# A change to a kernel

A Trainium2 kernel in raw Bass. Each change is traced through the code before it is run; then its result is given, and at the end why.

## The inputs

From the reference program:

~~~python
D_MODEL = 1024
BATCH = 1
SEQ = 256
DEPTH = 2
HEAD_DIM = 64
ATT_HEADS = (D_MODEL // 2) // HEAD_DIM
ATT_WIDTH = ATT_HEADS * HEAD_DIM
DILATED_BRANCHES = ((128, 1), (512, 4), (2048, 16))
ATT_BLOCK = 128
CONV_WIDTH = D_MODEL // 4
CONV_K = 3
GLA_HEADS = 4
GLA_VAL_WIDTH = D_MODEL // 4
GLA_KEY_WIDTH = GLA_VAL_WIDTH // 2
GLA_DV = GLA_VAL_WIDTH // GLA_HEADS
GLA_DK = GLA_KEY_WIDTH // GLA_HEADS
GLA_GATE_RANK = 16
GLA_GATE_TAU = 16.0
GLA_CHUNK = 32
MIX_WIDTH = ATT_WIDTH + CONV_WIDTH + GLA_VAL_WIDTH
IN_WIDTHS = (ATT_WIDTH, ATT_WIDTH, ATT_WIDTH,
             CONV_WIDTH, CONV_WIDTH, CONV_WIDTH,
             GLA_KEY_WIDTH, GLA_KEY_WIDTH,
             GLA_VAL_WIDTH, GLA_VAL_WIDTH,
             GLA_GATE_RANK)
IN_TOTAL = sum(IN_WIDTHS)
D_FF_DENSE = 2816
N_EXPERTS = 8
TOP_K = 2
D_FF_EXPERT = 3584
ROPE_THETA = 10000.0
EPS = 1e-6
NEG = -1e30
kernel_name = "hybrid_dilated_conv_gla_moe_trunk"
_drawn_inputs = setup_inputs
def setup_inputs(seed: int = 0) -> dict:
    key = jax.random.key(seed)
    ks = jax.random.split(key, 20)
    n_dense = (DEPTH + 1) // 2
    n_moe = DEPTH // 2
    nrm = jax.random.normal
    f32 = jnp.float32
    return {
        "x": nrm(ks[0], (BATCH, SEQ, D_MODEL), f32),
        "mix_norm": 1.0 + 0.02 * nrm(ks[1], (DEPTH, D_MODEL), f32),
        "w_in": nrm(ks[2], (DEPTH, D_MODEL, IN_TOTAL), f32) * D_MODEL ** -0.5,
        "w_gate_lr": nrm(ks[3], (DEPTH, GLA_GATE_RANK, GLA_KEY_WIDTH), f32) * GLA_GATE_RANK ** -0.5,
        "b_gate_lr": 0.1 * nrm(ks[4], (DEPTH, GLA_KEY_WIDTH), f32),
        "conv_w": nrm(ks[5], (DEPTH, CONV_K, CONV_WIDTH), f32) * CONV_K ** -0.5,
        "gla_norm": 1.0 + 0.02 * nrm(ks[6], (DEPTH, GLA_VAL_WIDTH), f32),
        "w_out": nrm(ks[7], (DEPTH, MIX_WIDTH, D_MODEL), f32) * MIX_WIDTH ** -0.5,
        "ffn_norm": 1.0 + 0.02 * nrm(ks[8], (DEPTH, D_MODEL), f32),
        "dense_w_gate": nrm(ks[9], (n_dense, D_MODEL, D_FF_DENSE), f32) * D_MODEL ** -0.5,
        "dense_w_up": nrm(ks[10], (n_dense, D_MODEL, D_FF_DENSE), f32) * D_MODEL ** -0.5,
        "dense_w_down": nrm(ks[11], (n_dense, D_FF_DENSE, D_MODEL), f32) * D_FF_DENSE ** -0.5,
        "router": nrm(ks[12], (n_moe, D_MODEL, N_EXPERTS), f32) * D_MODEL ** -0.5,
        "exp_w_gate": nrm(ks[13], (n_moe, N_EXPERTS, D_MODEL, D_FF_EXPERT), f32) * D_MODEL ** -0.5,
        "exp_w_up": nrm(ks[14], (n_moe, N_EXPERTS, D_MODEL, D_FF_EXPERT), f32) * D_MODEL ** -0.5,
        "exp_w_down": nrm(ks[15], (n_moe, N_EXPERTS, D_FF_EXPERT, D_MODEL), f32) * D_FF_EXPERT ** -0.5,
        "final_norm": 1.0 + 0.02 * nrm(ks[16], (D_MODEL,), f32),
    }
def setup_inputs(seed=0):
    import zlib
    import numpy as np
    out = dict(_drawn_inputs(seed))
    spreads = {}
    factors = {'gla_norm': 3.219, 'final_norm': 2.866}
    for name, (base, spread) in spreads.items():
        noise = np.random.default_rng([zlib.crc32(name.encode()), seed]).standard_normal(out[name].shape)
        drawn = base * np.exp(spread * noise) if base else spread * noise
        out[name] = __import__('jax').numpy.asarray(drawn.astype(out[name].dtype))
    for name, factor in factors.items():
        out[name] = (out[name] * factor).astype(out[name].dtype)
    return out
~~~

## The kernel

This version passes the check below. Parts that the changes do not touch are left out, as marked.

~~~python
from contextlib import ExitStack
import numpy as np
import concourse.bass as bass
from concourse import mybir
F32 = mybir.dt.float32
F32R = mybir.dt.float32r
I32 = mybir.dt.int32
U32 = mybir.dt.uint32
U8 = mybir.dt.uint8
ALU = mybir.AluOpType
ACT = mybir.ActivationFunctionType
AX_X = mybir.AxisListType.X
P = 128
D = 1024
SEQ = 256
# ... lines 16 to 30 left out
N_EXP = 8
F_EXP = 3584
FB = 256
UNIT = 2048
RAW = 6
SPLIT = 3
MIX_UNITS = 16
DENSE_BLOCKS = F_DENSE // FB
EXP_BLOCKS = F_EXP // FB
DENSE_UNITS = 3 * DENSE_BLOCKS
EXP_UNITS = 3 * EXP_BLOCKS
PAIRS = EXP_BLOCKS // 2
BASE_MIX = (0, MIX_UNITS + DENSE_UNITS)
BASE_DENSE = MIX_UNITS
BASE_MOE = 2 * MIX_UNITS + DENSE_UNITS
# ... lines 46 to 56 left out
C_ID, C_TRI, C_ONES, C_STRI, C_IOTA = 0, 128, 256, 384, 512
# ... lines 58 to 89 left out
    for n, half in enumerate(LEVELS[1:]):
# ... lines 91 to 95 left out
def build(nc, x, stream, w_z, w_gate, conv_w, gla_gain, gains, router, gain_t, consts, masks, out):
    with ExitStack() as ctx:
        def sb(name, shape, dt=F32):
            return ctx.enter_context(nc.sbuf_tensor(name, shape, dt))
        def sem(name):
            return ctx.enter_context(nc.semaphore(name))
        ps = ctx.enter_context(nc.psum_tensor("ps", [P, 8, 512], F32))
# ... lines 103 to 121 left out
        gate_x = sb("gate_x", [P, 2, FB])
        act_x = sb("act_x", [P, 2, FB])
        aT_hi = sb("aT_hi", [P, 2, 2, P], F32R)
        aT_lo = sb("aT_lo", [P, 2, 2, P], F32R)
# ... lines 126 to 155 left out
        ident = cst[:, C_ID:C_ID + P]
# ... lines 157 to 196 left out
        g_qk = act_x[:, :, :]
        bcum = work[:, 768:1024]
        c_gate = gate_x[:, :, :]
# ... lines 200 to 220 left out
        in_x0, in_x1, in_gain0, in_ident, in_cst, in_mask, in_small, in_gain, in_wz = (
            sem(n) for n in ("in_x0", "in_x1", "in_gain0", "in_ident", "in_cst", "in_mask", "in_small", "in_gain", "in_wz"))
        first_in, first_hi, first_lo = sem("first_in"), sem("first_hi"), sem("first_lo")
        gain_ps = sem("gain_ps")
        landed = [sem(f"landed{i}") for i in range(RAW)]
        hi_done, lo_done, unit_used = sem("hi_done"), sem("lo_done"), sem("unit_used")
        dve_chain, act_chain, pool_chain = sem("dve_chain"), sem("act_chain"), sem("pool_chain")
        sq_act, hn_done, hnT_ps, hnT_hi, hnT_lo = (sem(n) for n in ("sq_act", "hn_done", "hnT_ps", "hnT_hi", "hnT_lo"))
        gain_used, first_tile, res_done = sem("gain_used"), sem("first_tile"), sem("res_done")
        wz_h, wz_l, zT_ps, zT_cp, zl_ps = (sem(n) for n in ("wz_h", "wz_l", "zT_ps", "zT_cp", "zl_ps"))
        zlog_done, loga_done, b_ps, b_cp = (sem(n) for n in ("zlog_done", "loga_done", "b_ps", "b_cp"))
        rope_mul, rope_add, qT_ps, kT_ps, qT_cp, kT_cp = (sem(n) for n in ("rope_mul", "rope_add", "qT_ps", "kT_ps", "qT_cp", "kT_cp"))
        v_cp, f_cp, t_cp = sem("v_cp"), sem("f_cp"), sem("t_cp")
        s_ps, s_max, s_exp, pT_ps, pT_cp, att_ps, att_norm, att_T, att_hi, att_lo = (
            sem(n) for n in ("s_ps", "s_max", "s_exp", "pT_ps", "pT_cp", "att_ps", "att_norm", "att_T", "att_hi", "att_lo"))
        conv_u, conv_g, conv_out, conv_hi, conv_lo = (sem(n) for n in ("conv_u", "conv_g", "conv_out", "conv_hi", "conv_lo"))
        dec_sub, dec_exp, qe_done, ke_done, lv_ps, lv_cp, o_ps, o_sq, o_done, oT_ps, oT_hi, oT_lo = (
            sem(n) for n in ("dec_sub", "dec_exp", "qe_done", "ke_done", "lv_ps", "lv_cp", "o_ps", "o_sq", "o_done",
                             "oT_ps", "oT_hi", "oT_lo"))
        class FfnSems:
            def __init__(self, name):
                self.gu_first = sem(f"{name}_gu_first")
                self.silu = sem(f"{name}_silu")
                self.mul = sem(f"{name}_mul")
                self.aT_ps = sem(f"{name}_aT_ps")
                self.aT_hi = sem(f"{name}_aT_hi")
                self.aT_lo = sem(f"{name}_aT_lo")
        fd, fm = FfnSems("dense"), FfnSems("moe")
        rt_g, rt_h, rt_l, lg_ps, lg_exp_in, lg_exp, chosen_done, pos_ps, total_ps, route_done, tok_h, tok_l = (
            sem(n) for n in ("rt_g", "rt_h", "rt_l", "lg_ps", "lg_exp_in", "lg_exp", "chosen_done", "pos_ps", "total_ps", "route_done", "tok_h", "tok_l"))
        place_done, dense_root = sem("place_done"), sem("dense_root")
        half_aT_ps, half_aT_hi, half_aT_lo = sem("half_aT_ps"), sem("half_aT_hi"), sem("half_aT_lo")
        half_tile, row_gain, row_root, row_ready = sem("half_tile"), sem("row_gain"), sem("row_root"), sem("row_ready")
        disp_done, ga_ps, ga_act, ga_dve, gaT_ps, ga_hi, ga_lo, slot_ps, slot_cp, y_hi, y_lo = (
            sem(n) for n in ("disp_done", "ga_ps", "ga_act", "ga_dve", "gaT_ps", "ga_hi", "ga_lo", "slot_ps", "slot_cp", "y_hi", "y_lo"))
        sc_ps, sc_add = sem("sc_ps"), sem("sc_add")
        tok_out, none_set, none_out, id_ps, id_cp, ga_in, y_done, y_out, row_done, fin_in = (
            sem(n) for n in ("tok_out", "none_set", "none_out", "id_ps", "id_cp", "ga_in", "y_done", "y_out", "row_done", "fin_in"))
        end_half, end_hi, end_lo, end_ps, over_done = (sem(n) for n in ("end_half", "end_hi", "end_lo", "end_ps", "over_done"))
        fin_dve, fin_act, hg_dve, hg_pool, root_done, out_sem = (
            sem(n) for n in ("fin_dve", "fin_act", "hg_dve", "hg_pool", "root_done", "out_sem"))
        end_w_hi, end_w_lo = sem("end_w_hi"), sem("end_w_lo")
        def load_unit(sp, n, d=0, row=None):
# ... lines 264 to 266 left out
            src = stream[row] if isinstance(row, int) else stream[bass.ds(row, 1)].rearrange("a p c -> (a p) c")
            sp.dma_start(raw[:, n % RAW, :], src).then_inc(landed[n % RAW], 16)
# ... lines 269 to 279 left out
        def lo_unit(dve, n, d=0):
            dve.wait_ge(hi_done, d * RAW + (n + 1))
            nc.vector.tensor_tensor(home(n, 1), raw[:, n % RAW, :], home(n, 0).bitcast(F32),
                                    ALU.subtract).then_inc(lo_done, 1)
        PASSES = ((0, 0), (1, 0), (0, 1))
        ALL_EXP = N_EXP * EXP_UNITS // RAW
        def w(n, part, a, b):
            return home(n, part)[:, a:b]
        def used(eng, n, d=0):
            eng.wait_ge(unit_used, d * RAW + n)
        block = ctx.enter_context(nc.Block())
        @block.sync
        def _(sp):
# ... lines 293 to 306 left out
            for n in range(BASE_MIX[1] - DENSE_UNITS % RAW, BASE_MOE):
                load_unit(sp, n)
            firsts, pair = (0, 1, 3, 4), (6, 7, 9, 10, 2, 5)
            for j, at in enumerate(firsts):
                load_unit(sp, BASE_MOE + j, row=BASE_MOE + at)
            with sp.Fori(0, N_EXP * PAIRS - 1) as i:
                for j, at in enumerate(pair):
                    load_unit(sp, BASE_MOE + 4 + j, i, row=i * RAW + (BASE_MOE + at))
# ... lines 315 to 330 left out
            with sp.If(n_over > 0):
                with sp.Fori(0, n_over) as k:
                    e = sp.value_load(over_i[0:1, bass.ds(k + 1, 1)], min_val=0, max_val=N_EXP - 1)
                    d = k * EXP_LAPS + ALL_EXP
                    for j, at in enumerate(firsts):
                        load_unit(sp, BASE_MOE + j, d, row=e * EXP_UNITS + (BASE_MOE + at))
                    with sp.Fori(0, PAIRS - 1) as i:
                        for j, at in enumerate(pair):
                            load_unit(sp, BASE_MOE + 4 + j, d + i, row=e * EXP_UNITS + i * RAW + (BASE_MOE + at))
                    for j, at in enumerate((-4, -1)):
                        load_unit(sp, BASE_MOE + EXP_UNITS - 2 + j, d, row=e * EXP_UNITS + (BASE_MOE + EXP_UNITS + at))
# ... lines 342 to 347 left out
        def _(pool):
# ... lines 349 to 421 left out
            pool.wait_ge(y_out, 16 * (N_EXP - 1))
# ... lines 423 to 432 left out
        def _(act):
# ... lines 434 to 438 left out
            def copy(dst, src, scale=1.0):
                return nc.scalar.activation(dst, src, ACT.Copy, scale=scale)
# ... lines 441 to 454 left out
            def norm_first():
# ... lines 456 to 460 left out
                copy(w_hi[:, 0, 0:UNIT // 2], raw[:, 0, 0:UNIT // 2]).then_inc(first_hi, 1)
                act.wait_ge(landed[0], 16)
                copy(w_hi[:, 0, UNIT // 2:UNIT], raw[:, 0, UNIT // 2:UNIT]).then_inc(hi_done, 1)
# ... lines 464 to 468 left out
            def mixer(L):
# ... lines 470 to 474 left out
                copy(wz_hi[:, :, :], wz[:, :, :]).then_inc(wz_h, 1)
# ... lines 476 to 483 left out
                copy(zT[0:2 * RANK, :], ps[0:2 * RANK, 7, 0:SEQ]).then_inc(zT_cp, 1)
# ... lines 485 to 491 left out
                if L == 0:
                    act.wait_ge(rt_g, 1)
                    copy(rt_hi[:, :, :], rt[:, :, :]).then_inc(rt_h, 1)
                act.wait_ge(qT_ps, L + 1)
                copy(qT[:, :, :], ps[:, 4:6, :].rearrange("p b (a t) -> p (b a) t", a=2), -HD ** -0.5).then_inc(qT_cp, 1)
                split(6)
                split(7)
                used(act, n0 + 6)
                copy(v_sb[:, :, :], ps[:, 0:2, :]).then_inc(v_cp, 1)
# ... lines 501 to 508 left out
                def probsT_copy(hd):
# ... lines 510 to 512 left out
                    copy(probsT[:, hd % 2, :], ps[:, 6, 0:3 * P]).then_inc(pT_cp, 1)
                def att_copy(g):
                    act.wait_ge(att_T, 2 * L + g + 1)
                    copy(mixT_hi[:, 2 * g:2 * g + 2, :], ps[:, 4 + g, :].rearrange("p (a t) -> p a t", a=2)).then_inc(att_hi, 1)
# ... lines 517 to 532 left out
                used(act, n0 + 8)
                copy(g_qk[:, 0, :], ps[:, 2, 0:SEQ], GK ** -0.5).then_inc(f_cp, 1)
                copy(g_qk[:, 1, :], ps[:, 2, SEQ:2 * SEQ]).then_inc(f_cp, 1)
                probsT_copy(5)
                probs_exp(7)
                copy(cc[:, :, :], ps[:, 3, :].rearrange("p (f t) -> p f t", f=2)).then_inc(f_cp, 1)
# ... lines 539 to 544 left out
                used(act, n0 + 10)
                copy(c_gate, ps[:, 1, :].rearrange("p (f t) -> p f t", f=2)).then_inc(conv_g, 1)
                split(12)
                split(13)
                used(act, n0 + 12)
                copy(gvo[:, :, :], ps[:, 2:4, :]).then_inc(t_cp, 1)
                split(14)
                act.wait_ge(conv_out, L + 1)
                copy(mixT_hi[:, 4:6, :], cy[:, :, :]).then_inc(conv_hi, 1)
                act.wait_ge(t_cp, 2 * L + 1)
                nc.scalar.activation(gvo[:, :, SEQ:2 * SEQ], gvo[:, :, SEQ:2 * SEQ], ACT.Silu).then_inc(t_cp, 1)
# ... lines 556 to 559 left out
                for f in range(2):
                    copy(mixT_hi[:, 6 + f, :], ps[:, 5 + f, 0:SEQ], gg[:, L, f:f + 1]).then_inc(oT_hi, 1)
            def ffn_block(S, tiles, B, par, n, d=0):
                for t in range(tiles):
                    s = t if tiles == 2 else par
                    if t < tiles - 1:
                        act.wait_ge(S.gu_first, B + 1)
                    else:
                        used(act, n, d)
                    nc.scalar.activation(gate_x[:, s, :], ps[:, 4 + s, 0:FB], ACT.Silu,
                                         scale=rs[:, t:t + 1] if tiles == 2 else 1.0).then_inc(S.silu, 1)
            def last_block(n):
                for t in range(TT):
                    if t == 0:
                        act.wait_ge(fd.gu_first, DENSE_BLOCKS)
                    else:
                        used(act, n)
                    nc.scalar.activation(gate_x[:, t, :], ps[:, 4 + t, 0:FB], ACT.Silu, scale=rs[:, t:t + 1]).then_inc(fd.silu, 1)
                    if t == 1:
                        hi_unit(act, END_UNIT + 2)
                    act.wait_ge(half_aT_ps, t + 1)
# ... lines 581 to 590 stand in the diff
            def gather_hi(e, q, bank=2):
                for g in range(2):
                    act.wait_ge(gaT_ps, e * 2 + (g + 1))
                    copy(xT_hi[:, 4 * g:4 * g + 4, q * P:(q + 1) * P],
                         ps[:, bank + g, :].rearrange("p (k s) -> p k s", k=4)).then_inc(ga_hi, 1)
            def y_copy(e, n, d):
                used(act, n, d)
                if e:
                    act.wait_ge(y_out, 16 * e)
                copy(y_sb, ps[:, 0:2, :].rearrange("p a d -> p (a d)")).then_inc(y_done, 1)
            def expert_out(k, n, d):
                used(act, n, d)
                act.wait_ge(slot_cp, 3 * (k + 2))
# ... lines 604 to 636 stand in the diff
            normed_hi(1, 0)
            squares(1, 0)
            hi_unit(act, n0 + 1)
            hi_unit(act, n0 + 2)
# ... lines 641 to 643 left out
            ffn_block(fd, 2, 0, 0, n0 + 2)
            hi_unit(act, n0 + 3)
            with act.Fori(0, (DENSE_BLOCKS - 1) // 2 - 1) as i:
                for p in range(2):
                    B = i * 2 + p
                    m = n0 + 4 + 3 * p
                    hi_unit(act, m, i)
                    ffn_aT(fd, 2, B, p)
                    hi_unit(act, m + 1, i)
                    ffn_block(fd, 2, B + 1, 0, m, i)
# ... lines 654 to 656 left out
            ffn_aT(fd, 2, DENSE_BLOCKS - 3, 0)
            hi_unit(act, m + 1)
            ffn_block(fd, 2, DENSE_BLOCKS - 2, 0, m)
# ... lines 660 to 662 left out
            ffn_aT(fd, 2, DENSE_BLOCKS - 2, 1)
# ... lines 664 to 666 left out
            def row_scale(t):
                act.wait_ge(row_gain, t + 1)
                act.wait_ge(row_root, t + 1)
                copy(hn[:, t, :], hn[:, t, :], rs[:, t:t + 1]).then_inc(row_ready, 1)
            squares(3, 0)
            normed_hi(3, 0)
            hi_unit(act, BASE_MOE)
# ... lines 674 to 678 left out
            hi_unit(act, BASE_MOE + 1)
            row_scale(1)
            hi_unit(act, BASE_MOE + 2)
# ... lines 682 to 687 left out
            for e in range(1, N_EXP - 1):
                expert(e, e % 2, e * EXP_LAPS, True, True)
            last = N_EXP - 1
# ... lines 691 to 695 left out
            copy(ys_hi[:, 0:512], ps[:, 0, :], w_slot[:, 0:1]).then_inc(end_hi, 1)
            used(act, ALL_UNITS)
            copy(ys_hi[:, 512:D], ps[:, 1, :], w_slot[:, 0:1]).then_inc(y_hi, 1)
# ... lines 699 to 702 left out
            copy(spare[:, 0, 0:512], hg[0], rs[:, 0:1]).then_inc(fin_act, 1)
            act.wait_ge(hg_dve, 1)
            copy(spare[:, 1, 512:D], hg[1], rs[:, 1:2]).then_inc(fin_act, 1)
            with act.If(n_over > 0):
                copy(tok_hi[:, :, :], hn[:, :, :]).then_inc(tok_h, 1)
                with act.Fori(0, n_over) as k:
                    e = k + N_EXP
                    d = k * EXP_LAPS + ALL_EXP
                    hi_unit(act, BASE_MOE, d)
                    hi_unit(act, BASE_MOE + 1, d)
                    gathered(k)
                    gather_hi(e, 0)
                    hi_unit(act, BASE_MOE + 2, d)
                    first_pair(e, d)
                    expert(e, 0, d, False, False)
                    expert_out(k, BASE_MOE + EXP_UNITS, d)
# ... lines 719 to 722 left out
        def _(dve):
# ... lines 724 to 728 left out
            def rsqrt_mean(src, n, width, y):
# ... lines 730 to 786 left out
            def normed_lo(i, t, halves=(0, 1)):
                for half in halves:
                    dve.wait_ge(hnT_hi, 4 * i + 2 * t + half + 1)
                    hi = xT_hi[:, 4 * half:4 * half + 4, t * P:(t + 1) * P].bitcast(F32)
                    nc.vector.tensor_tensor(xT_lo[:, 4 * half:4 * half + 4, t * P:(t + 1) * P],
                                            ps[:, 2 * t + half, :].rearrange("p (k q) -> p k q", k=4), hi,
                                            ALU.subtract).then_inc(hnT_lo, 1)
# ... lines 794 to 807 left out
            def norm_first():
# ... lines 809 to 811 left out
                nc.vector.tensor_tensor(w_lo[:, 0, 0:UNIT // 2], raw[:, 0, 0:UNIT // 2], w_hi[:, 0, 0:UNIT // 2].bitcast(F32),
                                        ALU.subtract).then_inc(first_lo, 1)
                normed_lo(0, 0, (0,))
                dve.wait_ge(hi_done, 1)
                nc.vector.tensor_tensor(w_lo[:, 0, UNIT // 2:UNIT], raw[:, 0, UNIT // 2:UNIT],
                                        w_hi[:, 0, UNIT // 2:UNIT].bitcast(F32), ALU.subtract).then_inc(lo_done, 1)
# ... lines 818 to 834 left out
            def mixer(L):
# ... lines 836 to 840 left out
                nc.vector.tensor_tensor(wz_lo[:, :, :], wz[:, :, :], wz_hi[:, :, :].bitcast(F32), ALU.subtract).then_inc(wz_l, 1)
# ... lines 842 to 868 left out
                nc.vector.scalar_tensor_tensor(out=log_a[:, :, :], in0=zl, scalar=0.0, in1=z_log[:, :, :], op0=ALU.min,
                                               op1=ALU.subtract).then_inc(loga_done, 1)
                split(5)
                split(6)
                if L == 0:
                    dve.wait_ge(rt_h, 1)
                    nc.vector.tensor_tensor(rt_lo[:, :, :], rt[:, :, :], rt_hi[:, :, :].bitcast(F32), ALU.subtract).then_inc(rt_l, 1)
# ... lines 876 to 905 left out
                def att_rest(g):
                    dve.wait_ge(att_hi, 2 * L + g + 1)
                    nc.vector.tensor_tensor(mixT_lo[:, 2 * g:2 * g + 2, :], ps[:, 4 + g, :].rearrange("p (a t) -> p a t", a=2),
                                            mixT_hi[:, 2 * g:2 * g + 2, :].bitcast(F32), ALU.subtract).then_inc(att_lo, 1)
                def level(n):
# ... lines 911 to 914 left out
                    if n == 0:
                        m = msk[:, 7, :].unsqueeze(1).unsqueeze(1).to_broadcast([P, GH, TT, P])
                        src = ps[:, 4:8, 0:SEQ].rearrange("p h (t q) -> p h t q", t=TT)
                        nc.vector.tensor_tensor(gat[:, :, :, :], src, m, ALU.mult).then_inc(lv_cp, 1)
                    elif n == 8:
                        nc.vector.tensor_copy(gax[:, :, :], ps[:, 4:8, at:at + P]).then_inc(lv_cp, 1)
                    else:
                        half = LEVELS[n]
                        src = ps[:, 4:8, at:at + P].rearrange("p h (i j) -> p h i j", j=half)
                        dst = gat[:, :, :, :].rearrange("p h t (i s j) -> p h (t i) s j", s=2, j=half)[:, :, :, 1, :]
                        m = msk[:, n - 1, :].rearrange("p (i j) -> p i j", j=half).unsqueeze(1).to_broadcast(
                            [P, GH, P // half, half])
                        nc.vector.copy_predicated(dst, m, src).then_inc(lv_cp, 1)
# ... lines 928 to 952 left out
                used(dve, n0 + 10)
# ... lines 954 to 965 left out
                nc.vector.tensor_tensor(mixT_lo[:, 4:6, :], cy, mixT_hi[:, 4:6, :].bitcast(F32), ALU.subtract).then_inc(conv_lo, 1)
# ... lines 967 to 975 left out
                for f in range(2):
                    dve.wait_ge(oT_hi, 2 * L + f + 1)
                    nc.vector.scalar_tensor_tensor(out=mixT_lo[:, 6 + f, :], in0=ps[:, 5 + f, 0:SEQ],
                                                   scalar=gg[:, L, f:f + 1], in1=mixT_hi[:, 6 + f, :].bitcast(F32),
# ... lines 980 to 991 stand in the diff
            def last_block():
                for t in range(TT):
                    dve.wait_ge(fd.silu, (DENSE_BLOCKS - 1) * TT + t + 1)
                    scaled_up(t).then_inc(fd.mul, 1)
                    lo_unit(dve, END_UNIT + 1 + t)
                    dve.wait_ge(half_aT_hi, t + 1)
                    nc.vector.tensor_tensor(end_aT_lo[:, t, :, :], ps[:, 6, t * FB:(t + 1) * FB].rearrange("p (f q) -> p f q", f=2),
# ... lines 999 to 1011 stand in the diff
                    ins = nc.vector.tensor_scalar(disp[:, t, :], iota, 128.0 if over else 0.0, s, ALU.add, ALU.is_equal)
                ins.then_inc(disp_done, 1)
            def token_ids(e):
# ... lines 1015 to 1023 left out
            def gather_lo(e, q, halves=(0, 1), bank=2):
                for g in halves:
                    dve.wait_ge(ga_hi, e * 2 + (g + 1))
                    nc.vector.tensor_tensor(xT_lo[:, 4 * g:4 * g + 4, q * P:(q + 1) * P],
                                            ps[:, bank + g, :].rearrange("p (k s) -> p k s", k=4),
                                            xT_hi[:, 4 * g:4 * g + 4, q * P:(q + 1) * P].bitcast(F32),
                                            ALU.subtract).then_inc(ga_lo, 1)
# ... lines 1031 to 1036 left out
            def expert_out(k):
                dve.wait_ge(y_hi, k + 2)
                nc.vector.scalar_tensor_tensor(out=ys_lo[:, :], in0=ps[:, 0:2, :].rearrange("p a d -> p (a d)"),
                                               scalar=w_slot[:, 0:1], in1=ys_hi[:, :].bitcast(F32), op0=ALU.mult,
                                               op1=ALU.subtract).then_inc(y_lo, 1)
            def scatter_add(k, t):
                dve.wait_ge(sc_ps, k * 2 + (t + 3))
                for half in range(2):
                    ins = nc.vector.tensor_tensor(h[:, t, half * 512:(half + 1) * 512], h[:, t, half * 512:(half + 1) * 512],
                                                  ps[:, 2 + half, :], ALU.add)
# ... lines 1047 to 1059 stand in the diff
                        gather_lo(e + 1, 1 - q, (p - 4,))
                    if p in (2, 3, 4, 5) and not follow and k is None:
# ... lines 1062 to 1068 stand in the diff
                        rows()
                    if p == 2 and follow:
                        token_ids(e + 1)
# ... lines 1072 to 1089 stand in the diff
            lo_unit(dve, n0)
            normed_lo(1, 0)
            lo_unit(dve, n0 + 1)
            residual_gain(1, 1, n0)
# ... lines 1094 to 1099 left out
            ffn_block(fd, 2, 0, 0, n0 + 2)
            lo_unit(dve, n0 + 3)
            with dve.Fori(0, (DENSE_BLOCKS - 1) // 2 - 1) as i:
                for p in range(2):
                    B = i * 2 + p
                    m = n0 + 4 + 3 * p
                    lo_unit(dve, m, i)
                    ffn_aT(fd, 2, B, p)
                    lo_unit(dve, m + 1, i)
                    ffn_block(fd, 2, B + 1, 0, m, i)
# ... lines 1110 to 1112 left out
            ffn_aT(fd, 2, DENSE_BLOCKS - 3, 0)
            lo_unit(dve, m + 1)
            ffn_block(fd, 2, DENSE_BLOCKS - 2, 0, m)
# ... lines 1116 to 1118 left out
            ffn_aT(fd, 2, DENSE_BLOCKS - 2, 1)
# ... lines 1120 to 1123 left out
            def two_best(t):
                dve.wait_ge(lg_ps, t + 1)
                link(nc.vector.tensor_copy(lg[:, t, :], ps[:, 7 - t, N_EXP:2 * N_EXP]))
                link(nc.vector.tensor_tensor(lg[:, t, :], ps[:, 7 - t, 0:N_EXP], lg[:, t, :], ALU.add))
                link(nc.vector.max(mx8[:, t, :], lg[:, t, :]))
                ins = nc.vector.max_index(ix8[:, t, :], mx8[:, t, :], lg[:, t, :])
                nc.vector.tensor_tensor(tw[:, t, 0:1], mx8[:, t, 1:2], mx8[:, t, 0:1], ALU.subtract).then_inc(lg_exp_in, 1)
                link(ins)
                link(nc.vector.tensor_tensor(tops[:, :, t, :], iota8.unsqueeze(1).to_broadcast([P, 2, N_EXP]),
                                             ix8[:, t, 0:2].unsqueeze(2).to_broadcast([P, 2, N_EXP]), ALU.is_equal))
                nc.vector.tensor_tensor(chosen[:, t, :], top1[:, t, :], top2[:, t, :], ALU.add).then_inc(chosen_done, 1)
            def place(t):
                dve.wait_ge(chosen_done, t + 1)
                dve.wait_ge(pos_ps, t + 1)
                link(nc.vector.scalar_tensor_tensor(out=slot[:, t, :], in0=ps[:, 4 + t, 0:N_EXP], scalar=1.0, in1=chosen[:, t, :],
# ... lines 1139 to 1177 left out
            def lo_half(n, half):
                c = slice(half * UNIT // 2, (half + 1) * UNIT // 2)
                dve.wait_ge(hi_done, n + 1)
                ins = nc.vector.tensor_tensor(home(n, 1)[:, c], raw[:, n % RAW, c], home(n, 0)[:, c].bitcast(F32), ALU.subtract)
# ... lines 1182 to 1211 left out
            for half in range(2):
# ... lines 1213 to 1217 left out
                nc.vector.scalar_tensor_tensor(out=ys_lo[:, c], in0=ps[:, half, :], scalar=w_slot[:, 0:1],
                                               in1=ys_hi[:, c].bitcast(F32), op0=ALU.mult,
                                               op1=ALU.subtract).then_inc(y_lo if half else end_lo, 1)
# ... lines 1221 to 1236 left out
            with dve.If(n_over > 0):
                dve.wait_ge(tok_h, 1)
                nc.vector.tensor_tensor(tok_lo[:, :, :], hn[:, :, :], tok_hi[:, :, :].bitcast(F32), ALU.subtract).then_inc(tok_l, 1)
# ... lines 1240 to 1266 left out
        def _(pe):
# ... lines 1268 to 1331 left out
            def whole(pieces):
                for _ in pieces:
                    pass
# ... lines 1335 to 1423 left out
            def mixer(L):
# ... lines 1425 to 1476 left out
                def run(count):
                    for _ in range(count):
                        next(pieces)
# ... lines 1480 to 1509 left out
                for f in range(2):
                    for t in range(TT):
                        last = nc.tensor.transpose(ps[:, 5 + f, t * P:(t + 1) * P], cc[:, t, f * P:(f + 1) * P], ident)
                last.then_inc(oT_ps, 1)
                if L == 0:
                    run(14)
                    norm(1, 0)
                    whole(pieces)
# ... lines 1518 to 1528 left out
                whole(pieces)
# ... lines 1530 to 1538 left out
                whole(first)
                busy(2)
                whole(first_tokens(1))
            def busy(count):
                for _ in range(count):
                    nc.tensor.matmul(ps[:, 3, 0:P], ident, ident, start=True, stop=True)
            def some(pieces, count):
                for _ in range(count):
                    next(pieces)
            def prefix_first():
                pe.wait_ge(chosen_done, 1)
                nc.tensor.matmul(ps[:, 4, 0:N_EXP], stri, chosen[:, 0, :], start=True, stop=True).then_inc(pos_ps, 1)
                nc.tensor.matmul(ps[:, 5, 0:N_EXP], ones, chosen[:, 0, :], start=True, stop=False)
                nc.tensor.matmul(ps[:, 7, 16:24], ones, chosen[:, 0, :], start=True, stop=False)
            def prefix_second():
                pe.wait_ge(chosen_done, 2)
                nc.tensor.matmul(ps[:, 5, 0:N_EXP], stri, chosen[:, 1, :], start=False, stop=True).then_inc(pos_ps, 1)
                nc.tensor.matmul(ps[:, 7, 16:24], ones, chosen[:, 1, :], start=False, stop=True).then_inc(total_ps, 1)
            def first_tokens(t):
                pe.wait_ge(place_done, t + 1)
                pe.wait_ge(row_ready, t + 1)
                for half in range(2):
                    for kk in range(4):
                        k = 4 * half + kk
                        last = nc.tensor.matmul(ps[:, half, kk * P:(kk + 1) * P], hn[:, t, k * P:(k + 1) * P],
                                                disp[:, t, :].bitcast(F32), start=(t == 0 and kk == 0), stop=(t == TT - 1),
                                                skip_group_check=True)
# ... lines 1566 to 1580 stand in the diff
                                last = nc.tensor.matmul(ps[:, 4 + s, :], (xT_hi, xT_lo)[xp][:, k, x * P:(x + 1) * P],
                                                        w((n + half), wp, kk * 512, (kk + 1) * 512),
                                                        start=(k == 0 and xp == wp), stop=(k == KT - 1 and wp == 1))
                        if half == 1 and t < tiles - 1:
                            last.then_inc(S.gu_first, 1)
                    last.then_inc(unit_used, 1)
                    if half == 0:
                        yield
# ... lines 1589 to 1599 stand in the diff
                        for xp, wp in PASSES:
                            last = nc.tensor.matmul(ps[:, 2 * t + half, :], (a_hi, a_lo)[xp][:, f, :],
                                                    w(n, wp, f * D + half * 512, f * D + (half + 1) * 512),
                                                    start=(first and f == 0 and xp == wp),
                                                    stop=(final and f == 1 and wp == 1), skip_group_check=True)
                return last
            def down(S, tiles, B, par, n, d, first, final):
                unit_ready(n, d)
                pe.wait_ge(S.aT_lo, B + 1)
                for t in range(tiles):
                    s = t if tiles == 2 else par
                    last = down_tile(n, t, aT_hi[:, s], aT_lo[:, s], first, final)
                last.then_inc(unit_used, 1)
            def dense_end(n):
                B, g = DENSE_BLOCKS - 2, n - 3
                def half_aT(t):
                    pe.wait_ge(fd.mul, (DENSE_BLOCKS - 1) * TT + t + 1)
                    for f in range(2):
                        c = t * FB + f * P
                        last = nc.tensor.transpose(ps[:, 6, c:c + P], act_x[:, t, f * P:(f + 1) * P], ident)
                    last.then_inc(half_aT_ps, 1)
                for half in range(2):
                    unit_ready(g + half)
                    for t in range(TT):
                        if half == 0:
                            pe.wait_ge(fd.mul, B * TT + t + 1)
# ... lines 1626 to 1636 left out
                    if half == 0:
                        act_T(fd, 2, B, 1)
                unit_ready(n - 1)
                pe.wait_ge(fd.aT_lo, B + 1)
                down_tile(n - 1, 0, aT_hi[:, 0], aT_lo[:, 0], False, False)
# ... lines 1642 to 1645 left out
                down_tile(n - 1, 1, aT_hi[:, 1], aT_lo[:, 1], False, False).then_inc(unit_used, 1)
# ... lines 1647 to 1652 left out
                                                skip_group_check=True)
                    if half == 0:
                        norm(2, 0, (0,))
                last.then_inc(unit_used, 1)
# ... lines 1657 to 1663 stand in the diff
                            last = nc.tensor.matmul(ps[:, half, :], (aT_hi, aT_lo)[xp][:, LAST % 2, f, :],
                                                    w(n, wp, f * D + half * 512, f * D + (half + 1) * 512),
                                                    start=False, stop=(f == 1 and wp == 1), skip_group_check=True)
                    last.then_inc(unit_used if half else end_half, 1)
                for half in range(2):
# ... lines 1669 to 1672 left out
                    for t in range(TT):
                        for part, src in enumerate((ys_hi, ys_lo)):
                            last = nc.tensor.matmul(ps[:, 2 + 2 * t + half, :], slotT[:, t * P:(t + 1) * P],
                                                    src[:, half * 512:(half + 1) * 512], start=(part == 0), stop=(part == 1))
                        last.then_inc(sc_ps if half else end_ps, 1)
            def step(S, tiles, B, p, n, d, first, then_down=True):
                gu = gate_up(S, tiles, B + 1, 1 - p, n, d)
                next(gu)
                act_T(S, tiles, B, p)
                for _ in gu:
                    pass
                if then_down:
                    down(S, tiles, B, p, n + 2, d, first, False)
# ... lines 1686 to 1691 left out
            def gather(e, k):
                pe.wait_ge(disp_done, e)
                pe.wait_ge(slot_cp, k * 3 + 3)
                for half in range(2):
                    for t in range(TT):
                        for part, src in enumerate((tok_hi, tok_lo)):
                            last = nc.tensor.matmul(ps[:, 2 + half, :], disp[:, t, :], src[:, t, half * 512:(half + 1) * 512],
                                                    start=(t + part == 0), stop=(t + part == TT))
                last.then_inc(ga_ps, 1)
            def gather_T(e, k=None):
# ... lines 1702 to 1706 left out
                for half in range(2):
                    for kk in range(4):
                        last = nc.tensor.transpose(ps[:, 2 + half, kk * P:(kk + 1) * P], gath[:, half, kk * P:(kk + 1) * P],
                                                   ident)
                    last.then_inc(gaT_ps, 1)
            def slot_tables(e, col):
                for t in range(TT):
                    nc.tensor.transpose(ps[:, 2, t * P:(t + 1) * P], disp[:, t, :].bitcast(F32), ident)
# ... lines 1715 to 1719 left out
            def scatter(k, t):
# ... lines 1721 to 1725 left out
                for half in range(2):
                    for part, src in enumerate((ys_hi, ys_lo)):
                        last = nc.tensor.matmul(ps[:, 2 + half, :], slotT[:, t * P:(t + 1) * P],
                                                src[:, half * 512:(half + 1) * 512], start=(part == 0), stop=(part == 1))
# ... lines 1730 to 1750 stand in the diff
                        slot_tables(e, col)
                    if p == 3 and follow:
# ... lines 1753 to 1767 stand in the diff
                first_pair(e, d)
            pe.wait_ge(pool_chain, 1)
            pe.wait_ge(in_gain0, 16)
# ... lines 1771 to 1789 left out
            for e in range(1, N_EXP - 1):
                expert(e, e, e % 2, e * EXP_LAPS, True, True)
            last_e = N_EXP - 1
# ... lines 1793 to 1796 left out
            with pe.If(n_over > 0):
                pe.wait_ge(tok_l, 1)
                with pe.Fori(0, n_over) as k:
                    e = k + N_EXP
                    ex = pe.value_load(over_i[0:1, bass.ds(k + 1, 1)], min_val=0, max_val=N_EXP - 1)
# ... lines 1802 to 1809 left out
def lay_out(inp):
# ... lines 1811 to 1816 left out
    def ffn(g, u, d):
        nb = g.shape[1] // FB
        gu = np.stack([g.reshape(D, nb, FB), u.reshape(D, nb, FB)], 2).reshape(D, nb * 2 * FB)
        gu = by_unit(gu, 2 * FB).reshape(nb, 2, P, UNIT)
        dn = by_unit(d, D)
        out = [gu[0]]
        for b in range(1, nb):
            out += [gu[b], dn[b - 1:b]]
        return out + [dn[nb - 1:nb]]
    def by_block(g, u, d):
        nb = g.shape[1] // FB
        gu = np.stack([g.reshape(D, nb, FB), u.reshape(D, nb, FB)], 2).reshape(D, nb * 2 * FB)
        gu = by_unit(gu, 2 * FB).reshape(nb, 2, P, UNIT)
        return [np.concatenate([gu, by_unit(d, D)[:, None]], 1).reshape(nb * 3, P, UNIT)]
    order = ((0, 1536), (2304, 2560), (1792, 2048), (2048, 2304), (1536, 1792), (2560, 3072))
    units = []
    for L in range(DEPTH):
# ... lines 1834 to 1837 left out
        else:
            for e in range(N_EXP):
# ... lines 1840 to 1846 left out
    router = a["router"][0].reshape(KT, P, N_EXP).transpose(1, 0, 2)
# ... lines 1848 to 1863 left out
~~~

## The check

Each version is built for the chip and then run in the instruction-level simulator with its race detector on. The run must end, and the outputs must be finite and agree with the reference within bounds. A version can fail by a data race, a semaphore race, a deadlock, NaN or inf, wrong values, a read of memory that it has not written, or a refusal by the build. The simulator fills memory that was never written with NaN and refuses most reads of bytes that still belong to an earlier tile.

## Change 1, to the kernel above

~~~diff
--- before.py
+++ after.py
@@ -581,10 +581,13 @@
                     copy(end_aT_hi[:, t, :, :], ps[:, 6, t * FB:(t + 1) * FB].rearrange("p (f q) -> p f q", f=2)).then_inc(half_aT_hi, 1)
             def ffn_aT(S, tiles, B, par):
                 act.wait_ge(S.aT_ps, B + 1)
-                if tiles == 2:
-                    copy(aT_hi[:, :, :, :], ps[:, 6 + par, :].rearrange("p (t f q) -> p t f q", t=2, f=2)).then_inc(S.aT_hi, 1)
-                else:
-                    copy(aT_hi[:, par, :, :], ps[:, 6 + par, 0:FB].rearrange("p (f q) -> p f q", f=2)).then_inc(S.aT_hi, 1)
+                copy(aT_hi[:, :, :, :], ps[:, 6 + par, :].rearrange("p (t f q) -> p t f q", t=2, f=2)).then_inc(S.aT_hi, 1)
+            def pair_silu(g, n, d):
+                used(act, n, d)
+                nc.scalar.activation(gate_x[:, :, :], ps[:, 4:6, 0:FB], ACT.Silu).then_inc(fm.silu, 1)
+            def pair_aT(g):
+                act.wait_ge(fm.aT_ps, g + 1)
+                copy(aT_hi[:, :, :, :].rearrange("p b f q -> p b (f q)"), ps[:, 6:8, 0:FB]).then_inc(fm.aT_hi, 1)
             def gathered(k):
                 act.wait_ge(ga_ps, k + 1)
                 copy(gath[:, 0, :], ps[:, 2, :]).then_inc(ga_act, 1)
@@ -604,33 +607,28 @@
                 copy(ys_hi[:, :], ps[:, 0:2, :].rearrange("p a d -> p (a d)"), w_slot[:, 0:1]).then_inc(y_hi, 1)
             def expert(e, q, d, before, follow):
                 for p in range(PAIRS if follow else PAIRS - 1):
-                    B, m = e * EXP_BLOCKS + 2 * p, BASE_MOE + 4 + 6 * p
+                    g, m = e * PAIRS + p, BASE_MOE + 4 + 6 * p
                     ends = not follow and p == PAIRS - 2
                     hi_unit(act, m + 2, d)
-                    ffn_aT(fm, 1, B, 0)
-                    ffn_aT(fm, 1, B + 1, 1)
+                    pair_aT(g)
                     hi_unit(act, m + 3, d)
-                    ffn_block(fm, 1, B + 2, 0, m + 2, d)
                     hi_unit(act, m + 4, d)
                     if p == 0 and before:
                         y_copy(e - 1, m, d)
                     hi_unit(act, m + 5, d)
-                    ffn_block(fm, 1, B + 3, 1, m + 4, d)
+                    pair_silu(g + 1, m + 4, d)
                     hi_unit(act, m + 6, d)
-                    if ends:
-                        ffn_aT(fm, 1, B + 2, 0)
                     hi_unit(act, m + 7, d)
                     if ends:
-                        ffn_aT(fm, 1, B + 3, 1)
+                        pair_aT(g + 1)
                     if p == 3 and follow:
                         gather_hi(e + 1, 1 - q)
             def first_pair(e, d):
-                n, B = BASE_MOE, e * EXP_BLOCKS
+                n = BASE_MOE
                 hi_unit(act, n + 3, d)
-                ffn_block(fm, 1, B, 0, n + 2, d)
                 hi_unit(act, n + 4, d)
                 hi_unit(act, n + 5, d)
-                ffn_block(fm, 1, B + 1, 1, n + 4, d)
+                pair_silu(e * PAIRS, n + 4, d)
             mixer(0)
             n0 = BASE_DENSE
             hi_unit(act, n0)
@@ -980,12 +978,8 @@
                                                    op0=ALU.mult, op1=ALU.subtract).then_inc(oT_lo, 1)
             def ffn_block(S, tiles, B, par, n, d=0):
                 for t in range(tiles):
-                    s = t if tiles == 2 else par
                     dve.wait_ge(S.silu, B * tiles + (t + 1))
-                    if tiles == 2:
-                        scaled_up(t).then_inc(S.mul, 1)
-                    else:
-                        nc.vector.tensor_tensor(act_x[:, s, :], gate_x[:, s, :], ps[:, 4 + s, FB:2 * FB], ALU.mult).then_inc(S.mul, 1)
+                    scaled_up(t).then_inc(S.mul, 1)
             def scaled_up(t):
                 return nc.vector.scalar_tensor_tensor(out=act_x[:, t, :], in0=ps[:, 4 + t, FB:2 * FB], scalar=rs[:, t:t + 1],
                                                       in1=gate_x[:, t, :], op0=ALU.mult, op1=ALU.mult)
@@ -999,13 +993,16 @@
                                             end_aT_hi[:, t, :, :].bitcast(F32), ALU.subtract).then_inc(half_aT_lo, 1)
             def ffn_aT(S, tiles, B, par):
                 dve.wait_ge(S.aT_hi, B + 1)
-                if tiles == 2:
-                    dst, hi = aT_lo[:, :, :, :], aT_hi[:, :, :, :]
-                    src = ps[:, 6 + par, :].rearrange("p (t f q) -> p t f q", t=2, f=2)
-                else:
-                    dst, hi = aT_lo[:, par, :, :], aT_hi[:, par, :, :]
-                    src = ps[:, 6 + par, 0:FB].rearrange("p (f q) -> p f q", f=2)
-                nc.vector.tensor_tensor(dst, src, hi.bitcast(F32), ALU.subtract).then_inc(S.aT_lo, 1)
+                nc.vector.tensor_tensor(aT_lo[:, :, :, :], ps[:, 6 + par, :].rearrange("p (t f q) -> p t f q", t=2, f=2),
+                                        aT_hi[:, :, :, :].bitcast(F32), ALU.subtract).then_inc(S.aT_lo, 1)
+            def pair_mul(g):
+                dve.wait_ge(fm.silu, g + 1)
+                nc.vector.tensor_tensor(act_x[:, :, :], gate_x[:, :, :], ps[:, 4:6, FB:2 * FB], ALU.mult).then_inc(fm.mul, 1)
+            def pair_aT(g):
+                dve.wait_ge(fm.aT_hi, g + 1)
+                nc.vector.tensor_tensor(aT_lo[:, :, :, :].rearrange("p b f q -> p b (f q)"), ps[:, 6:8, 0:FB],
+                                        aT_hi[:, :, :, :].rearrange("p b f q -> p b (f q)").bitcast(F32),
+                                        ALU.subtract).then_inc(fm.aT_lo, 1)
             def dispatch(e, over):
                 for t in range(TT):
                     s = slot[:, t, e:e + 1] if isinstance(e, int) else slot[:, t, bass.ds(e, 1)]
@@ -1047,13 +1044,11 @@
                 ins.then_inc(sc_add, 1)
             def expert(e, q, d, follow, k=None):
                 for p in range(PAIRS if follow else PAIRS - 1):
-                    B, m = e * EXP_BLOCKS + 2 * p, BASE_MOE + 4 + 6 * p
+                    g, m = e * PAIRS + p, BASE_MOE + 4 + 6 * p
                     ends = not follow and p == PAIRS - 2
                     lo_unit(dve, m + 2, d)
-                    ffn_aT(fm, 1, B, 0)
-                    ffn_aT(fm, 1, B + 1, 1)
+                    pair_aT(g)
                     lo_unit(dve, m + 3, d)
-                    ffn_block(fm, 1, B + 2, 0, m + 2, d)
                     if p == 1 and follow:
                         dispatch(e + 1, False)
                     if p in (4, 5) and follow:
@@ -1062,7 +1057,7 @@
                         combine(*divmod(p - 2, 2))
                     lo_unit(dve, m + 4, d)
                     lo_unit(dve, m + 5, d)
-                    ffn_block(fm, 1, B + 3, 1, m + 4, d)
+                    pair_mul(g + 1)
                     if isinstance(e, int) and e == 0 and p == 0:
                         crowded()
                     if isinstance(e, int) and e == 0 and p == 1:
@@ -1072,18 +1067,15 @@
                     if p == 2 and not follow:
                         slots(k)
                     lo_unit(dve, m + 6, d)
-                    if ends:
-                        ffn_aT(fm, 1, B + 2, 0)
                     lo_unit(dve, m + 7, d)
                     if ends:
-                        ffn_aT(fm, 1, B + 3, 1)
+                        pair_aT(g + 1)
             def first_pair(e, d):
-                n, B = BASE_MOE, e * EXP_BLOCKS
+                n = BASE_MOE
                 lo_unit(dve, n + 3, d)
-                ffn_block(fm, 1, B, 0, n + 2, d)
                 lo_unit(dve, n + 4, d)
                 lo_unit(dve, n + 5, d)
-                ffn_block(fm, 1, B + 1, 1, n + 4, d)
+                pair_mul(e * PAIRS)
             mixer(0)
             n0 = BASE_DENSE
             residual_gain(1, 0, n0)
@@ -1566,15 +1558,15 @@
                         if t == TT - 1 and kk == 3:
                             last.then_inc(gaT_ps, 1)
                         yield
-            def gate_up(S, tiles, B, par, n, d, wait_mul=True, slots_of=None, q=0):
+            def gate_up(S, tiles, B, par, n, d, slots_of=None, q=0):
                 for half in range(2):
                     if slots_of is not None:
                         pe.wait_ge(ga_lo, slots_of * 2 + (half + 1))
                     unit_ready(n + half, d)
                     for t in range(tiles):
                         s, x = (t, t) if tiles == 2 else (par, q)
-                        if half == 0 and wait_mul:
-                            pe.wait_ge(S.mul, (B - 1) * 2 + (t + 1) if tiles == 2 else B - 1)
+                        if half == 0 and tiles == 2:
+                            pe.wait_ge(S.mul, (B - 1) * 2 + (t + 1))
                         for kk in range(4):
                             k = 4 * half + kk
                             for xp, wp in PASSES:
@@ -1589,11 +1581,16 @@
             def act_T(S, tiles, B, par):
                 pe.wait_ge(S.mul, (B + 1) * tiles)
                 for t in range(tiles):
-                    s = t if tiles == 2 else par
                     for f in range(2):
                         c = t * FB + f * P
-                        last = nc.tensor.transpose(ps[:, 6 + par, c:c + P], act_x[:, s, f * P:(f + 1) * P], ident)
+                        last = nc.tensor.transpose(ps[:, 6 + par, c:c + P], act_x[:, t, f * P:(f + 1) * P], ident)
                 last.then_inc(S.aT_ps, 1)
+            def pair_T(g):
+                pe.wait_ge(fm.mul, g + 1)
+                for par in range(2):
+                    for f in range(2):
+                        last = nc.tensor.transpose(ps[:, 6 + par, f * P:(f + 1) * P], act_x[:, par, f * P:(f + 1) * P], ident)
+                last.then_inc(fm.aT_ps, 1)
             def down_tile(n, t, a_hi, a_lo, first, final, inner=(0, 1)):
                 for half in range(2):
                     for f in inner:
@@ -1657,7 +1654,7 @@
                 norm(2, 0, (1,))
             def expert_end(e, n):
                 unit_ready(n)
-                pe.wait_ge(fm.aT_lo, e * EXP_BLOCKS + EXP_BLOCKS)
+                pe.wait_ge(fm.aT_lo, e * PAIRS + PAIRS)
                 for half in range(2):
                     for f in range(2):
                         for xp, wp in PASSES:
@@ -1730,21 +1727,17 @@
                 last.then_inc(sc_ps, 1)
             def expert(e, col, q, d, before, follow, ends=False):
                 for p in range(PAIRS):
-                    B, m = e * EXP_BLOCKS + 2 * p, BASE_MOE + 4 + 6 * p
+                    g, m = e * PAIRS + p, BASE_MOE + 4 + 6 * p
                     final = p == PAIRS - 1
                     if final and not follow:
-                        down(fm, 1, B, 0, m, d, False, False)
+                        down(fm, 1, g, 0, m, d, False, False)
                         if not ends:
-                            down(fm, 1, B + 1, 1, m + 1, d, False, True)
+                            down(fm, 1, g, 1, m + 1, d, False, True)
                         return
                     x = 1 - q if final else q
-                    gu = gate_up(fm, 1, B + 2, 0, m, d, slots_of=e + 1 if final else None, q=x)
-                    if p == 0 and not before:
-                        next(gu)
-                    act_T(fm, 1, B, 0)
-                    act_T(fm, 1, B + 1, 1)
-                    whole(gu)
-                    whole(gate_up(fm, 1, B + 3, 1, m + 2, d, q=x))
+                    pair_T(g)
+                    whole(gate_up(fm, 1, 0, 0, m, d, slots_of=e + 1 if final else None, q=x))
+                    whole(gate_up(fm, 1, 0, 1, m + 2, d, q=x))
                     if p == 2 and follow:
                         token_ids(e + 1)
                     if p == 2 and not follow:
@@ -1753,15 +1746,13 @@
                         gather_T(e + 1)
                     if p == 0 and before:
                         pe.wait_ge(y_done, e)
-                    down(fm, 1, B, 0, m + 4, d, p == 0, False)
+                    down(fm, 1, g, 0, m + 4, d, p == 0, False)
                     if p == PAIRS - 2 and not follow:
-                        act_T(fm, 1, B + 2, 0)
-                    down(fm, 1, B + 1, 1, m + 5, d, False, final)
-                    if p == PAIRS - 2 and not follow:
-                        act_T(fm, 1, B + 3, 1)
+                        pair_T(g + 1)
+                    down(fm, 1, g, 1, m + 5, d, False, final)
             def first_pair(e, d):
-                whole(gate_up(fm, 1, e * EXP_BLOCKS, 0, BASE_MOE, d, wait_mul=False, slots_of=e))
-                whole(gate_up(fm, 1, e * EXP_BLOCKS + 1, 1, BASE_MOE + 2, d, wait_mul=False))
+                whole(gate_up(fm, 1, 0, 0, BASE_MOE, d, slots_of=e))
+                whole(gate_up(fm, 1, 0, 1, BASE_MOE + 2, d))
             def alone(e, d, k):
                 gather(e, k)
                 gather_T(e, k)
~~~

### Trace

1. The hunks in order.
 - ACT `ffn_aT`: loses its one-tile form. New `pair_silu` reads banks 4-5 columns 0:256, writes `gate_x`, and increments `fm.silu` once per pair. New `pair_aT` reads banks 6-7 and writes both slots of `aT_hi`.
 - ACT `expert`/`first_pair`: block counts B become pair counts g. One SiLU and one aT copy serve each pair.
 - DVE `ffn_block`: two-tile only.
 - DVE `ffn_aT`, `pair_mul`, `pair_aT`: pair forms on `act_x`, `aT_lo`, banks 4-5 and 6-7, `fm.mul`, `fm.aT_lo`.
 - DVE `expert`/`first_pair`: same regrouping.
 - PE `gate_up`: `wait_mul` removed, and the one-tile wait on mul removed.
 - PE `act_T` is two-tile, and new `pair_T` does four transposes into banks 6 and 7 with one `fm.aT_ps`.
 - PE `expert_end`: threshold becomes `e * PAIRS + PAIRS`.
 - PE `expert`/`first_pair`: `pair_T(g)` goes ahead of both gate_ups. At the end `pair_T(g + 1)` stands between the two downs.

2. Operands. `ps[:, 4:6, 0:FB]` is [128,2,256], and so is `gate_x[:, :, :]`. `pair_mul` has one PSUM input and one SBUF input, and `pair_aT` on DVE likewise, which meets the limit of one PSUM tensor input. `aT_hi` is [128,2,2,128]; `"p b f q -> p b (f q)"` gives [128,2,256], matching `ps[:, 6:8, 0:FB]`. The f32 writes go to SBUF. Partitions come from dim 0. Legal.

3. Counts. PAIRS = 14 // 2 = 7. In expert 0, `first_pair` gives silu = 1 and mul = 1. PE `pair_T(0)` waits mul >= 1 and raises aT_ps to 1. ACT `pair_aT(0)` waits aT_ps >= 1, DVE waits aT_hi >= 1, and `down(fm, 1, 0, ...)` waits `S.aT_lo, B + 1` = 1. Trip p=3 has g=3: mul 4, aT_lo 4, then silu and mul reach 5. Trip p=6 with follow has g=6, and the DVE ends on `pair_mul(7)`, which is expert 1's pair 0. For the last expert e=7, p=5 gives g=54 and `pair_aT(g + 1)` raises aT_lo to 56; `expert_end` waits 7*7+7 = 56. For overflow expert e=8, `pair_silu(56)` raises silu to 57. The counts agree.

4. Can the banks 4-5 be overwritten while still read, with the gate_up wait gone? `pair_T(g)` stands before both gate_ups and waits `fm.mul, g + 1`, so DVE has finished its read of both banks. That DVE multiply itself waited for the ACT SiLU. Closed by `pe.wait_ge(fm.mul, g + 1)`. In an overflow lap's `first_pair`, the preceding `pair_T(g + 1)` did the same for the multiply's reads.

5. `gate_x` and `act_x`. ACT `pair_silu(g+1)` waits `used(act, m+4)`, reached only after PE issued gate units m..m+3, which follow `pair_T(g)` and thus the mul wait. `pair_mul(g+1)` waits that SiLU. The Trainium skill page on TensorE says MATMULs start and complete in program order, so the transposes' reads of `act_x` are over. Closed.

6. Banks 6-7. `pair_T(g+1)` follows `down(g, 0)`, which waited aT_lo >= g+1; that increment comes from the DVE read of both banks, itself after the ACT read. Both halves are therefore free, including in the end trip. Closed.

7. Is there a cycle? PE at trip p needs units m..m+3 split. ACT does hi(m+2), `pair_aT(g)`, hi(m+3), hi(m+4), hi(m+5), then the SiLU after m+3 is used. `pair_aT(g)` needs only `pair_T(g)`, which needs `pair_mul(g)`, issued on DVE before lo(m+2). With three split slots (`SPLIT = 3`), hi(m+5) needs unit m+2 consumed, which PE can reach. `down(g,0)` needs unit m+4 and aT_lo, both already supplied. No cycle.

8. Who may overwrite `aT_hi` and `aT_lo` in ordinary trips? The PE readers are `down(g,0)` on slot 0 at unit m+4 and `down(g,1)` on slot 1 at unit m+5. The next writer is ACT `pair_aT(g+1)`, waiting `fm.aT_ps, g + 2`. With follow, `pair_T(g+1)` sits in the next trip, after `down(g,1)`, so PE completion order covers both reads. Closed for p = 0..6 of experts 0 to 6.

9. The end trip: e=7, follow false, p=5, g=54, m = BASE_MOE+34. PE order is:
 `down(fm, 1, g, 0, m + 4, ...)`
 `pair_T(g + 1)` → aT_ps = 56
 `down(fm, 1, g, 1, m + 5, ...)`.
 ACT order is `pair_silu(g+1, m+4)`, hi(m+6), hi(m+7), `pair_aT(55)`. That last call waits aT_ps >= 56 and writes all of `aT_hi`, slot 1 included. The question is whether anything holds it until `down(54, 1)` has read slot 1.

10. Test. The aT_ps increment hangs on the last transpose, before the second down is issued, so it proves nothing about that down. The other candidate is hi_unit. Its body is left out, but three split slots mean unit m+7 = BASE_MOE+41 takes the place of m+4. The necessary wait is for m+4, the first down; unit m+5 uses another slot. The SiLU's `used(act, m + 4)` covers only units through m+3. No printed ACT wait names unit m+5.

11. The same trip on DVE: `pair_aT(55)` waits aT_hi >= 56 and writes `aT_lo[:, 1]`, which `down(54,1)` reads for the (1,0) pass. Its preceding `lo_unit` waits only hi_done. The down spans 12 matmuls of 512 columns, reading slot 1 up to the last, so the overlap is broad. The former code copied slot 0 after the first transposes and slot 1 only after `act_T(B + 3, 1)`, issued behind the second down. The pair write merged the slots while the transpose stayed ahead of that down.

12. Remaining places. `expert_end` reads `aT_hi[:, LAST % 2]` after aT_lo >= 56, so its producer is ordered. The final `down(55, 0)` waits 56 too. The overflow path, with follow False, repeats step 9's arrangement. gather_lo and combine keep their own waits. Callers of `gate_up` for the dense phase are partly left out, and nothing printed passes the removed argument.

13. Weighing. Banks, counts and progress close. The one fault is the write of slot 1 of `aT_hi` (then `aT_lo`) in the last expert's p=5 trip, unordered with PE's reads in `down(g, 1)`. The missing order exists on every schedule; wrong values could follow, but the race detector should speak first. The only reservation is the unseen hi_unit wait, which would need to be stricter than three slots demand. The forecast is a data race on `aT_hi`.

Verdict before the run: it fails with a data race (chance of passing: 6 in 100).

### Result

The version failed with a data race.

~~~text
RaceCondition: Single-core race (core 0)
WRITE(aT_hi) without proper synchronization with prior op READ(aT_hi) which is PE instruction #6608, but this WRITE is only synchronized with PE instructions through #6599.
Prior Instruction I-11958 :  PE Matmult out=[dt.float32@ps_set+512:[[4096, 128], [1, 512]]] in=[dt.float32r@w_lo_set+2560:[[6144, 128], [1, 512]], dt.float32r@aT_hi_set+256:[[512, 128], [1, 128]]] start_tensor_calc=False stop_tensor_calc=False tile_size=(128, 128) tile_position=(0, 0) 
Current Instruction I-2367 : ACT Activation wait:S[moe_aT_ps]>=56 out=[dt.float32r@aT_hi_set:[[512, 128], [1, 512]]] in=[dt.float32@ps_set+3072:[[4096, 128], [512, 2], [1, 256]], 0, 1, 0] func=ActivationFunctionType.Copy  update:S[moe_aT_hi]++1
~~~

## Trying a fix

Steps 9 to 11 found this. The write is ACT's `pair_aT(55)` behind `moe_aT_ps>=56`, which orders it only after PE #6599; PE #6608 reads `aT_hi_set+256`, slot 1, for `down(54, 1)`. The increment to 56 must follow that down.

~~~diff
--- before.py
+++ after.py
@@ -1748,7 +1748,7 @@
                         pe.wait_ge(y_done, e)
                     down(fm, 1, g, 0, m + 4, d, p == 0, False)
+                    down(fm, 1, g, 1, m + 5, d, False, final)
                     if p == PAIRS - 2 and not follow:
                         pair_T(g + 1)
-                    down(fm, 1, g, 1, m + 5, d, False, final)
             def first_pair(e, d):
                 whole(gate_up(fm, 1, 0, 0, BASE_MOE, d, slots_of=e))
~~~

`pair_T(g + 1)` now follows both downs, so `moe_aT_ps` reaches 56 only after every read of both slots, and DVE's write of `aT_lo` follows through `fm.aT_hi`. The overflow experts share the line. No count changes. ACT and DVE split units m+6 and m+7 before `pair_aT`, and unit m+5 needs nothing from that copy, so a deadlock is unlikely. A fault the race hid, or a left-out line, is the remaining risk. Chance of passing: 92 in 100.

The patched version passed the check.

The run confirms that both downs ahead of `pair_T(g + 1)` cure the race; it was not run on a chip. "must follow that down" is too strong: `used(act, m + 6, d)` ahead of ACT's `pair_aT(g + 1)` would give the order too. The pair form stays whole. Given up is the overlap of the last pair's copies with `down(fm, 1, g, 1, ...)`. The run called for no other mending, but what is printed does not show whether it entered the overflow path.

## Why change 1 failed

The rule comes from the message and the code: a write must be ordered after the earlier reads of its bytes, and an increment on a transpose orders nothing issued behind it. Before the change, slot 1 had its own copy, whose signal came from `act_T(fm, 1, B + 3, 1)`, behind its last reader.

A chip could be harmed too: the Trainium skill's architecture page says that engines run in parallel and that unsynchronized access to the same memory is a real hazard.

The trace in hindsight. The forecast of the trace was right. Steps 9 and 10 decided it and hold. Step 10 rested on the left-out body of `hi_unit`; the result settles that no stricter wait there covers the copy. Step 11's companion race on `aT_lo` slot 1 was not reported; in the patched version DVE's write follows ACT's copy through `fm.aT_hi`, so it is ordered as well. The overflow repeat in step 12 goes with the same moved lines.

To carry over. When two per-slot copies are merged into one under a single semaphore, check for each slot that the increment, or another wait ahead of the copy, orders the copy after that slot's last reader, above all in a peeled end trip where the producer is issued between two consumers.
